# A change to a kernel

A Trainium2 kernel in Tile. Each change is traced through the code before it is run; then its result is given, and at the end why.

## The inputs

From the reference program:

~~~python
D_MODEL = 2048
BATCH = 1
SEQ = 256
DEPTH = 2
CTX_LEN = 256
GRID_W = 64
MIX_WIDTH = D_MODEL
F_GROUPS = 4
F_WIDTH = MIX_WIDTH // 4
F_GDIM = F_WIDTH // F_GROUPS
POOL_WINDOWS = (2, 4, 8, 16)
P_GROUPS = len(POOL_WINDOWS)
P_WIDTH = MIX_WIDTH // 4
P_GDIM = P_WIDTH // P_GROUPS
RET_WIDTH = MIX_WIDTH // 2
RET_HEADS = 8
RET_DK = RET_WIDTH // RET_HEADS
RET_CHUNK = 128
N_BRANCH = 3
ROPE_BASE = 10000.0
EPS = 1e-6
F_X_OFF = 0
F_G_OFF = F_X_OFF + F_WIDTH
P_X_OFF = F_G_OFF + F_WIDTH
P_G_OFF = P_X_OFF + P_WIDTH
R_Q_OFF = P_G_OFF + P_WIDTH
R_K_OFF = R_Q_OFF + RET_WIDTH
R_V_OFF = R_K_OFF + RET_WIDTH
R_G_OFF = R_V_OFF + RET_WIDTH
MG_OFF = R_G_OFF + RET_WIDTH
IN_WIDTH = MG_OFF + N_BRANCH * D_MODEL
kernel_name = "hybrid_fourier_pool_retention_dit"
_drawn_inputs = setup_inputs
def setup_inputs(seed: int = 0) -> dict:
    key = jax.random.key(seed)
    ks = jax.random.split(key, 20)
    f32 = jnp.float32
    D = D_MODEL
    def nrm(k, shape, scale):
        return jax.random.normal(k, shape, f32) * scale
    base_decay = (5.0 + jnp.arange(RET_HEADS, dtype=f32)) * math.log(2.0)
    return {
        "x": nrm(ks[0], (BATCH, SEQ, D), 1.0),
        "c": nrm(ks[1], (BATCH, D), 1.0),
        "ctx": nrm(ks[2], (BATCH, CTX_LEN, D), 1.0),
        "c_ctx": nrm(ks[3], (D,), 1.0),
        "w_ada": nrm(ks[4], (DEPTH, D, 3 * D), D ** -0.5),
        "b_ada": nrm(ks[5], (DEPTH, 3 * D), 0.01),
        "norm_g": 1.0 + nrm(ks[6], (DEPTH, D), 0.02),
        "w_in": nrm(ks[7], (DEPTH, D, IN_WIDTH), D ** -0.5),
        "w_fourier": nrm(ks[8], (DEPTH, F_GROUPS, F_GDIM, F_GDIM), F_GDIM ** -0.5),
        "w_pool": nrm(ks[9], (DEPTH, P_GROUPS, P_GDIM, P_GDIM), P_GDIM ** -0.5),
        "pool_scale": 1.0 + nrm(ks[10], (DEPTH, P_WIDTH), 0.02),
        "ret_decay_logit": base_decay[None, None, :] + nrm(ks[11], (DEPTH, 2, RET_HEADS), 0.1),
        "w_up_fourier": nrm(ks[12], (DEPTH, F_WIDTH, D), F_WIDTH ** -0.5),
        "w_up_pool": nrm(ks[13], (DEPTH, P_WIDTH, D), P_WIDTH ** -0.5),
        "w_up_ret": nrm(ks[14], (DEPTH, RET_WIDTH, D), RET_WIDTH ** -0.5),
        "w_out": nrm(ks[15], (DEPTH, D, D), D ** -0.5),
        "final_norm_g": 1.0 + nrm(ks[16], (D,), 0.02),
    }
def setup_inputs(seed=0):
    import zlib
    import numpy as np
    out = dict(_drawn_inputs(seed))
    spreads = {}
    factors = {'b_ada': 3.219, 'norm_g': 2.99, 'pool_scale': 7.593, 'final_norm_g': 2.909}
    for name, (base, spread) in spreads.items():
        noise = np.random.default_rng([zlib.crc32(name.encode()), seed]).standard_normal(out[name].shape)
        drawn = base * np.exp(spread * noise) if base else spread * noise
        out[name] = __import__('jax').numpy.asarray(drawn.astype(out[name].dtype))
    for name, factor in factors.items():
        out[name] = (out[name] * factor).astype(out[name].dtype)
    return out
~~~

## The kernel

This version passes the check below.

~~~python
import math
from collections import deque
from contextlib import ExitStack
import numpy as np
import concourse.bass as bass
import concourse.tile as tile
from concourse import mybir
from concourse._compat import with_exitstack
F32 = mybir.dt.float32
F32R = mybir.dt.float32r
BF16 = mybir.dt.bfloat16
AF = mybir.ActivationFunctionType
ALU = mybir.AluOpType
AX = mybir.AxisListType
PSUM = bass.MemoryType.PSUM
P = 128
D = 2048
KT = D // P
DEPTH = 2
NTOK = 512
SEQ = 256
HEADS = 8
DK = 128
EPS = 1e-6
QSCALE = DK ** -0.5
C_FX, C_FG, C_PX, C_PG = 0, 512, 1024, 1536
C_Q, C_K, C_V, C_RG, C_MG = 2048, 3072, 4096, 5120, 6144
V_BADA = 0
V_G = V_BADA + DEPTH * 48
V_PS = V_G + DEPTH * KT
V_C = V_PS + DEPTH * 4
V_LG = V_C + KT * 2
V_N = V_LG + DEPTH * 16
@with_exitstack
def hybrid_kernel(ctx: ExitStack, tc: tile.TileContext, a: dict, out: bass.AP):
    nc = tc.nc
    V, S, T, G = nc.vector, nc.scalar, nc.tensor, nc.gpsimd
    n_name = [0]
    def nm(s):
        n_name[0] += 1
        return f"{s}_{n_name[0]}"
    const = ctx.enter_context(tc.tile_pool(name="const", bufs=1))
    st = ctx.enter_context(tc.tile_pool(name="st", bufs=1))
    hm = ctx.enter_context(tc.tile_pool(name="hm", bufs=2 * KT))
    sm = ctx.enter_context(tc.tile_pool(name="sm", bufs=8))
    accp = ctx.enter_context(tc.tile_pool(name="accp", bufs=5, space=PSUM))
    mxp = ctx.enter_context(tc.tile_pool(name="mxp", bufs=3, space=PSUM))
    def acc():
        return accp.tile([P, 512], F32, tag="acc", name=nm("acc"))
    def mx():
        return mxp.tile([P, 512], F32, tag="mx", name=nm("mx"))
    def gen(dtype=F32):
        return gp.tile([P, 512], dtype, tag="g", name=nm("g"))
    def hmt(dtype=F32R):
        return hm.tile([P, 512], dtype, tag="hm", name=nm("hm"))
    ident = const.tile([P, P], F32, name="ident")
    vec = const.tile([P, V_N], F32, name="vec")
    nc.sync.dma_start(out=vec, in_=a["vecs"])
    nc.gpsimd.dma_start(out=ident, in_=a["c_ident"])
    cw = const.tile([P, 4], F32, name="cw")
    nc.gpsimd.dma_start(out=cw, in_=a["c_w"])
    ones = const.tile([P, P], F32, name="ones")
    V.memset(ones, 1.0)
    ones_r = const.tile([P, P], F32R, name="ones_r")
    S.activation(ones_r, ones, AF.Copy)
    epst = const.tile([P, 1], F32, name="epst")
    V.memset(epst, EPS)
    sc = const.tile([P, KT, 2], F32, name="sc")
    S.activation(sc.rearrange("p k s -> p (k s)"), vec[:, V_C:V_C + 2 * KT], AF.Silu)
    b1 = const.tile([P, DEPTH, KT], F32, name="b1")
    for l in range(DEPTH):
        o = V_BADA + 48 * l + 16
        V.tensor_scalar(b1[:, l, :], vec[:, o:o + KT], 1.0, None, op0=ALU.add)
    lg = const.tile([P, DEPTH, 2, 8], F32, name="lg")
    wst = const.tile([P, DEPTH, 2, 2, 8], F32, name="wst")
    def decay_constants():
        nlg = DEPTH * 16
        lgx = vec[:, V_LG:V_LG + nlg]
        lgf = lg.rearrange("p l d h -> p (l d h)")
        def tiny(name):
            return sm.tile([P, nlg], F32, tag="tiny", name=nm(name))
        t_abs, t_e, t_d, t_s, t_s2, t_p = (tiny("t") for _ in range(6))
        V.tensor_scalar(t_abs, lgx, -1.0, None, op0=ALU.mult)
        V.tensor_tensor(t_abs, t_abs, lgx, op=ALU.max)
        yield
        S.activation(t_e, t_abs, AF.Exp, scale=-1.0)
        yield
        V.tensor_scalar(t_d, t_e, 2.0, None, op0=ALU.add)
        V.reciprocal(t_d, t_d)
        yield
        V.tensor_tensor(t_s, t_e, t_d, op=ALU.mult)
        yield
        V.tensor_tensor(t_s2, t_s, t_s, op=ALU.mult)
        yield
        V.tensor_scalar(t_p, t_s2, 2.0 / 17.0, 2.0 / 15.0, op0=ALU.mult, op1=ALU.add)
        for c in (13, 11, 9, 7, 5, 3, 1):
            V.tensor_tensor(t_p, t_p, t_s2, op=ALU.mult)
            yield
            V.tensor_scalar(t_p, t_p, 2.0 / c, None, op0=ALU.add)
            yield
        V.tensor_tensor(t_p, t_p, t_s, op=ALU.mult)
        yield
        V.tensor_scalar(lgf, lgx, 0.0, None, op0=ALU.min)
        V.tensor_tensor(lgf, lgf, t_p, op=ALU.subtract)
        yield
        for l in range(DEPTH):
            for t in range(2):
                for d in range(2):
                    V.tensor_scalar(wst[:, l, t, d, :], lg[:, l, d, :], cw[:, 2 * t + d:2 * t + d + 1], None, op0=ALU.mult)
        wstf = wst.rearrange("p l t d h -> p (l t d h)")
        S.activation(wstf, wstf, AF.Exp)
        yield
        V.tensor_scalar(wstf, wstf, QSCALE, None, op0=ALU.mult)
    gs = [const.tile([P, KT, 2], F32, name=f"gs{l}") for l in range(DEPTH)]
    sh = [const.tile([P, KT, 2], F32, name=f"sh{l}") for l in range(DEPTH)]
    def mm3(ps, A, B, first, last):
        (ah, al), (bh, bl) = A, B
        T.matmul(ps, ah, bh, start=first, stop=False)
        T.matmul(ps, ah, bl, start=False, stop=False)
        T.matmul(ps, al, bh, start=False, stop=last)
    def wview(name, l, c0, width):
        return a[name][l].rearrange("(k p) c -> p k c", p=P)[:, :, c0:c0 + width]
    bg = deque()
    class Steps:
        def __init__(self):
            self.q, self.now, self.free = deque(), 0.0, 0.0
        def append(self, fn, gap=2.0, after=5.0):
            self.q.append((fn, gap, self.now + after))
        def passed(self, us):
            self.now += us
            while self.q and self.now >= max(self.free, self.q[0][2]):
                fn, gap, ready = self.q.popleft()
                self.free = max(self.free, ready) + gap
                fn()
        def flush(self):
            while self.q:
                self.q.popleft()[0]()
    mix = Steps()
    class Block:
        def __init__(self, wsrc, nkt, width, units, act, done, before=None, keep=None):
            self.wsrc, self.nkt, self.width, self.units, self.act, self.done = wsrc, nkt, width, units, act, done
            self.before, self.keep = before, keep
            self.ps = None
        def load(self, k0):
            if self.keep and self.keep[k0] is not None:
                return None
            raw = st.tile([P, 2, 512], F32, tag="raw", bufs=4, name=nm("raw"))
            nc.sync.dma_start(out=raw[:, :, 0:self.width], in_=self.wsrc[:, k0:k0 + 2, :])
            return raw
        def split(self, k0, raw):
            if raw is None:
                return self.keep[k0]
            if self.keep is None:
                hi = st.tile([P, 2, 512], F32R, tag="whi", bufs=3, name=nm("whi"))
                lo = st.tile([P, 2, 512], F32R, tag="wlo", bufs=3, name=nm("wlo"))
                w = self.width
                S.activation(hi[:, :, 0:w], raw[:, :, 0:w], AF.Copy)
                V.tensor_tensor(lo[:, :, 0:w], raw[:, :, 0:w], hi[:, :, 0:w].bitcast(F32), op=ALU.subtract)
                return [(hi[:, kk, :], lo[:, kk, :]) for kk in range(2)]
            parts = []
            for kk in range(2):
                hi, lo = hmt(), gen(F32R)
                S.activation(hi, raw[:, kk, :], AF.Copy)
                V.tensor_tensor(lo, raw[:, kk, :], hi.bitcast(F32), op=ALU.subtract)
                parts.append((hi, lo))
            self.keep[k0] = parts
            return parts
        def products(self, k0, w):
            last = k0 + 2 == self.nkt
            if k0 == 0:
                if self.before:
                    self.before()
                self.ps = [None] * len(self.units)
            for u, (kind, c0, t0, n) in enumerate(self.units):
                if k0 == 0:
                    self.ps[u] = acc()
                ps = self.ps[u][:, 0:n]
                for kk in range(2):
                    kt = k0 + kk
                    wh, wl = w[kk]
                    if kind == "T":
                        mm3(ps, self.act(kt, t0, P), (wh[:, c0:c0 + n], wl[:, c0:c0 + n]), kt == 0, last and kk == 1)
                    else:
                        mm3(ps, (wh[:, c0:c0 + P], wl[:, c0:c0 + P]), self.act(kt, t0, n), kt == 0, last and kk == 1)
                if last:
                    self.done(u, self.ps[u])
                mix.passed(6 * n / 2400)
    def stream(blocks):
        chunks = [(b, k0) for b in blocks for k0 in range(0, b.nkt, 2)]
        n = len(chunks)
        raws, parts = {}, {}
        def ahead(i):
            if i < n:
                raws[i] = chunks[i][0].load(chunks[i][1])
        def prepare(i):
            if i < n:
                parts[i] = chunks[i][0].split(chunks[i][1], raws.pop(i))
        for i in range(4):
            ahead(i)
        for i in range(2):
            prepare(i)
        yield
        for i in range(n):
            prepare(i + 2)
            ahead(i + 4)
            chunks[i][0].products(chunks[i][1], parts.pop(i))
            if i % 8 in (1, 3, 5, 6, 7) and bg:
                bg.popleft()()
    h = [None] * KT
    with tc.tile_pool(name="start", bufs=1) as sp:
        sc32 = sp.tile([P, KT, 32], F32, tag="sc32", name="sc32")
        V.memset(sc32, 0.0)
        V.tensor_copy(sc32[:, :, 0:2], sc)
        wada = a["w_ada"][0].rearrange("(k p) c -> p k c", p=P)
        NF = 3
        width = 512 + NF * P
        wa, w0, wsp = {}, {}, []
        def load_ada(kb):
            for i in range(2):
                for q in range(2):
                    n = 2 * kb + (i if q else 0)
                    tag, bufs = (("raw", 4) if n % 3 < 2 else ("bgraw", 2)) if i == q else (("whi", 3) if i else ("wlo", 3))
                    w = st.tile([P, 2, 512], F32, tag=tag, bufs=bufs, name=nm("wa")).rearrange("p a (b c) -> p (a b) c", c=P)
                    nc.sync.dma_start(out=w, in_=wada[:, 8 * q:8 * q + 8, i * D + kb * P:i * D + (kb + 1) * P])
                    wa[kb, i, q] = w
        def load_first(kb):
            raw = sp.tile([P, 2, width], F32, tag="w0", bufs=2, name=nm("w0"))
            nc.sync.dma_start(out=raw[:, :, 0:512], in_=wview("w_in", 0, C_V, 512)[:, kb:kb + 2, :])
            nc.sync.dma_start(out=raw[:, :, 512:], in_=wview("w_in", 0, C_RG, NF * P)[:, kb:kb + 2, :])
            w0[kb], w0[kb + 1] = raw[:, 0, :], raw[:, 1, :]
        def first_products(kb, units):
            (whi, wlo), (hh, hl) = wsp[kb], h[kb]
            first, last = kb == 0, kb == KT - 1
            for u in units:
                if u < 4:
                    ts_ = slice(u * P, (u + 1) * P)
                    mm3(v0_acc[u], (hh[:, ts_], hl[:, ts_]), (whi[:, 0:512], wlo[:, 0:512]), first, last)
                else:
                    cs_ = slice(512 + (u - 4) * P, 512 + (u - 3) * P)
                    mm3(rg_acc[u - 4], (whi[:, cs_], wlo[:, cs_]), h[kb], first, last)
        def ada(kb):
            both = mx()
            ps = both[:, 0:2 * P]
            for i in range(2):
                for kt in range(KT):
                    g4 = kt % 4
                    T.matmul(ps[32 * g4:32 * g4 + 32, i * P:(i + 1) * P], sc32[:, kt, :], wa[kb, i, kt // 8][:, kt % 8, :],
                             start=kt < 4, stop=kt >= KT - 4, tile_position=(0, 32 * g4))
            asb = sp.tile([P, 2 * P], F32, tag="asb", bufs=2, name=nm("asb"))
            V.tensor_copy(asb, ps)
            return both[:, 2 * P:], asb
        decays = decay_constants()
        load_ada(0)
        xn = []
        for t in range(4):
            src = a["ctx"] if t < 2 else a["x"]
            xt = [hmt(F32) for _ in range(4)]
            for j in range(4):
                nc.sync.dma_start(out=xt[j], in_=src[0, (t % 2) * P:(t % 2 + 1) * P, 512 * j:512 * j + 512])
            xn.append(xt)
        load_first(0)
        load_ada(1)
        xnT = sp.tile([P, KT, 512], F32, tag="xnT", name="xnT")
        def normalize(t):
            ss = sm.tile([P, 4], F32, tag="sst", name=nm("ss"))
            for j in range(4):
                junk = sp.tile([P, 512], BF16, tag="junk", bufs=2, name=nm("junk"))
                S.activation(junk, xn[t][j], AF.Square, accum_out=ss[:, j:j + 1])
            rs = sm.tile([P, 1], F32, tag="rs", name=nm("rs"))
            V.tensor_reduce(rs, ss, axis=AX.X, op=ALU.add)
            S.activation(rs, rs, AF.Sqrt, scale=1.0 / D, bias=epst)
            V.reciprocal(rs, rs)
            for j in range(4):
                V.tensor_scalar(xn[t][j], xn[t][j], rs, None, op0=ALU.mult)
        def transposed_in(t):
            for q4 in range(4):
                pt = mx() if q4 % 2 else acc()
                for i in range(4):
                    T.transpose(pt[:, i * P:(i + 1) * P], xn[t][q4][:, i * P:(i + 1) * P], ident)
                eng = V.tensor_copy if q4 == 1 else S.copy
                eng(xnT[:, 4 * q4:4 * q4 + 4, t * P:(t + 1) * P], pt.rearrange("p (k c) -> p k c", k=4))
        started = ada(0)
        for t in range(5):
            if t < 4:
                normalize(t)
            if t:
                transposed_in(t - 1)
        v0_acc = [acc() for _ in range(4)]
        rg_acc = [acc(), mx(), mx()]
        for kb in range(KT):
            if kb % 2 == 0 and kb + 2 < KT:
                load_first(kb + 2)
            if kb + 2 < KT:
                load_ada(kb + 2)
            pst, asb = started if kb == 0 else ada(kb)
            if kb:
                first_products(kb - 1, range(2))
            for i in range(2):
                T.transpose(pst[:, i * P:(i + 1) * P], asb[:, i * P:(i + 1) * P], ident)
            red = sm.tile([P, 2, 2], F32, tag="red", name=nm("red"))
            V.tensor_reduce(red, pst.rearrange("p (i g r) -> p i r g", i=2, g=4)[:, :, 0:2, :], axis=AX.X, op=ALU.add)
            V.tensor_scalar(sh[0][:, kb, :], red[:, 0, :], vec[:, V_BADA + kb:V_BADA + kb + 1], None, op0=ALU.add)
            V.tensor_scalar(gs[0][:, kb, :], red[:, 1, :], b1[:, 0, kb:kb + 1], vec[:, V_G + kb:V_G + kb + 1], op0=ALU.add, op1=ALU.mult)
            h32 = sp.tile([P, 512], F32, tag="h32", bufs=2, name=nm("h32"))
            for s in range(2):
                V.tensor_scalar(h32[:, s * SEQ:(s + 1) * SEQ], xnT[:, kb, s * SEQ:(s + 1) * SEQ],
                                gs[0][:, kb, s:s + 1], sh[0][:, kb, s:s + 1], op0=ALU.mult, op1=ALU.add)
            hh, hl = hmt(), hmt()
            S.activation(hh, h32, AF.Copy)
            V.tensor_tensor(hl, h32, hh.bitcast(F32), op=ALU.subtract)
            h[kb] = (hh, hl)
            whi = sp.tile([P, width], F32R, tag="w0h", bufs=3, name=nm("w0h"))
            wlo = sp.tile([P, width], F32R, tag="w0l", bufs=3, name=nm("w0l"))
            S.activation(whi, w0[kb], AF.Copy)
            V.tensor_tensor(wlo, w0[kb], whi.bitcast(F32), op=ALU.subtract)
            wsp.append((whi, wlo))
            if kb:
                first_products(kb - 1, range(2, 4 + NF))
            for _ in range(2):
                next(decays, None)
        first_products(KT - 1, range(4 + NF))
        for _ in decays:
            pass
    gp = ctx.enter_context(tc.tile_pool(name="gp", bufs=38))
    g = gen
    def split(src, n=512, new=gen):
        if n <= 256:
            both = new(F32R)
            hh, hl = both[:, 0:256], both[:, 256:]
        else:
            hh, hl = new(F32R), new(F32R)
        S.activation(hh[:, 0:n], src[:, 0:n], AF.Copy)
        V.tensor_tensor(hl[:, 0:n], src[:, 0:n], hh[:, 0:n].bitcast(F32), op=ALU.subtract)
        return hh, hl
    gates = {}
    def bg_chunk(l, cols, vecs, finish):
        accs, raws = {}, {}
        todo = [(ci, c0, k0) for ci, c0 in enumerate(cols) for k0 in range(0, KT, 2)]
        def load(i):
            if i < len(todo):
                _, c0, k0 = todo[i]
                raws[i] = st.tile([P, 2, 512], F32, tag="bgraw", bufs=2, name=nm("bgraw"))
                nc.gpsimd.dma_start(out=raws[i], in_=wview("w_ada", l, c0, 512)[:, k0:k0 + 2, :])
        def unit(i):
            ci, _, k0 = todo[i]
            def run():
                if i == 0:
                    load(0)
                load(i + 1)
                raw = raws.pop(i)
                for kk in range(2):
                    for v in vecs:
                        s = sc[:, k0 + kk, v:v + 1]
                        if k0 + kk == 0:
                            accs[ci, v] = st.tile([P, 512], F32, tag="bga", bufs=4, name=nm("bga"))
                            V.tensor_scalar(accs[ci, v], raw[:, kk, :], s, None, op0=ALU.mult)
                        else:
                            V.scalar_tensor_tensor(accs[ci, v], raw[:, kk, :], s, accs[ci, v], op0=ALU.mult, op1=ALU.add)
            return run
        bg.extend(unit(i) for i in range(len(todo)))
        bg.append(lambda: None)
        bg.append(lambda: mix.append(lambda: finish(accs)))
    def bg_gate(l, j, vecs):
        c0 = 2 * D + 512 * j
        def finish(accs):
            bt = g()
            nc.gpsimd.dma_start(out=bt, in_=a["b_ada"][l, c0:c0 + 512].partition_broadcast(P))
            parts = {v: split(accs[0, v]) for v in vecs}
            def total(v):
                ps = mx()
                for i, part in enumerate(parts[v]):
                    T.matmul(ps, ones_r, part, start=i == 0, stop=i == 1)
                gt = g()
                V.tensor_tensor(gt, ps, bt, op=ALU.add)
                gates[l, v, j] = gt
            for v in vecs:
                mix.append(lambda v=v: total(v))
        bg_chunk(l, [c0], vecs, finish)
    def bg_mod(l, j):
        def finish(accs):
            ps = mx()
            for i in range(2):
                for v in range(2):
                    q = 2 * i + v
                    T.matmul(ps[32 * q:32 * q + 32, :], ones[:, 0:32], accs[i, v], start=True, stop=True, tile_position=(0, 32 * q))
            sb = g()
            V.tensor_copy(sb, ps)
            def spread():
                pt = mx()
                for i in range(4):
                    T.transpose(pt[:, i * P:(i + 1) * P], sb[:, i * P:(i + 1) * P], ident)
                vw = pt.rearrange("p (k i v r) -> p k i v r", k=4, i=2, v=2)
                ks = slice(4 * j, 4 * j + 4)
                o = V_BADA + 48 * l + 4 * j
                V.tensor_tensor(sh[l][:, ks, :], vw[:, :, 0, :, 0], vec[:, o:o + 4].unsqueeze(2).to_broadcast([P, 4, 2]), op=ALU.add)
                V.tensor_tensor(gs[l][:, ks, :], vw[:, :, 1, :, 0], b1[:, l, ks].unsqueeze(2).to_broadcast([P, 4, 2]), op=ALU.add)
                og = V_G + KT * l + 4 * j
                V.tensor_tensor(gs[l][:, ks, :], gs[l][:, ks, :], vec[:, og:og + 4].unsqueeze(2).to_broadcast([P, 4, 2]), op=ALU.mult)
            mix.append(spread)
        bg_chunk(l, [512 * j, D + 512 * j], (0, 1), finish)
    xres, h1 = {}, {}
    def layer(l):
        last = l == DEPTH - 1
        tok0, ntok = (0, NTOK) if not last else (SEQ, SEQ)
        seqs = (0, 1) if not last else (1,)
        tiles = (0, 1, 2, 3) if not last else (2, 3)
        blocks = []
        def hact(kt, t0, n):
            if l == 0:
                return tuple(x[:, t0:t0 + n] for x in h[kt])
            s, o = divmod(t0, SEQ)
            return tuple(x[:, o:o + n] for x in h1[kt, s])
        def flat(tiles_):
            return lambda kt, t0, n: tuple(x[:, t0:t0 + n] for x in tiles_[kt])
        def tblock(c0, tls, done):
            blocks.append(Block(wview("w_in", l, c0, 512), KT, 512, [("T", 0, t * P, 512) for t in tls], hact, lambda u, ps: done(tls[u], ps)))
        def fblock(c0, n, done):
            blocks.append(Block(wview("w_in", l, c0, n * P), KT, n * P, [("F", i * P, tok0, ntok) for i in range(n)], hact, done))
        def start_at_block(fn):
            i = len(blocks)
            def attach():
                old = blocks[i].before
                blocks[i].before = (lambda: (old(), fn())) if old else fn
            later.append(attach)
        later = []
        def silu(ps):
            o = g()
            S.activation(o[:, 0:ntok], ps[:, 0:ntok], AF.Silu)
            return o
        def evac(ps):
            o = g()
            S.copy(o, ps)
            return o
        cst = {}
        def retention_constants():
            for n in ("rope", "dpos", "dneg", "dcr"):
                cst[n] = g()
                nc.gpsimd.dma_start(out=cst[n], in_=a["c_" + n])
        rope_r = {}
        def rope_a(src, t):
            rope4 = cst["rope"].rearrange("p (t k c) -> p t k c", t=2, k=2)
            o, r2 = src[t], g()
            pv = o.rearrange("p (h f x c) -> p h f x c", h=4, f=2, x=2)
            rv = r2.rearrange("p (h f x c) -> p h f x c", h=4, f=2, x=2)
            sv = rope4[:, t - 2, 1, :].rearrange("p (f x c) -> p f x c", f=2, x=2)
            for x in range(2):
                G.tensor_tensor(rv[:, :, :, x, :], pv[:, :, :, 1 - x, :], sv[:, :, x, :].unsqueeze(1).to_broadcast([P, 4, 2, 32]), op=ALU.mult)
            rope_r[t] = r2
        def rope_b(src, t):
            rope4 = cst["rope"].rearrange("p (t k c) -> p t k c", t=2, k=2)
            o = src[t]
            ov = o.rearrange("p (h c) -> p h c", h=4)
            V.tensor_tensor(ov, ov, rope4[:, t - 2, 0, :].unsqueeze(1).to_broadcast([P, 4, P]), op=ALU.mult)
            V.tensor_tensor(o, o, rope_r.pop(t), op=ALU.add)
        silu_r, o_r, y_r = {}, {}, {}
        def gated(hd):
            if hd in silu_r and hd in o_r:
                yt, sr = o_r.pop(hd), silu_r.pop(hd)
                def product():
                    V.tensor_tensor(yt[:, 0:ntok], yt[:, 0:ntok], sr[:, 0:ntok], op=ALU.mult)
                def parts():
                    y_r[hd] = split(yt, ntok)
                mix.append(product, gap=0.8, after=0)
                mix.append(parts, gap=0.8, after=0)
        class Half:
            def __init__(self, half):
                self.half = half
                self.v, self.k, self.q = {}, {}, {}
                self.kT, self.qT, self.st, self.dec, self.at = {}, {}, {}, {}, {}
                self.osb, self.sq = {}, {}
            def v_done(self, t, ps):
                self.v[t] = evac(ps)
            def k_done(self, t, ps):
                self.k[t] = evac(ps)
                if t == 3:
                    for t2 in (2, 3):
                        mix.append(lambda t2=t2: rope_a(self.k, t2), gap=0.8, after=2.0)
                    mix.append(lambda: self.decayed(0), gap=1.6)
                    for t2 in (2, 3):
                        mix.append(lambda t2=t2: rope_b(self.k, t2), gap=1.0)
                    mix.append(lambda: (self.state(0), self.decayed(1)), gap=1.6)
                    for hh in range(4):
                        mix.append(lambda hh=hh: self.heads_T(self.k, (0, 1, 2, 3), self.kT, hh))
                    mix.append(lambda: self.state(1))
                    if last:
                        self.queue_heads()
            def q_done(self, t, ps):
                self.q[t] = evac(ps)
                if t == 3:
                    for t2 in (2, 3):
                        mix.append(lambda t2=t2: rope_a(self.q, t2), gap=1.2, after=2.0)
                    for t2 in (2, 3):
                        mix.append(lambda t2=t2: rope_b(self.q, t2), gap=1.0)
                    for hh in range(4):
                        mix.append(lambda hh=hh: self.heads_T(self.q, tiles, self.qT, hh))
                    if not last:
                        self.queue_heads()
            def queue_heads(self):
                for hh in range(4):
                    mix.append(lambda hh=hh: self.decays_a(hh), gap=1.0)
                for hh in range(4):
                    mix.append(lambda hh=hh: self.decays_b(hh), gap=1.0)
                for hh in range(5):
                    if hh < 4:
                        mix.append(lambda hh=hh: self.scores(hh))
                    if hh:
                        mix.append(lambda hh=hh: self.attend(hh - 1))
                    if hh > 1:
                        mix.append(lambda hh=hh: self.squares(hh - 2), gap=1.0)
                mix.append(lambda: self.squares(3), gap=1.0)
                for hh in range(4):
                    mix.append(lambda hh=hh: self.norm_a(hh))
                for hh in range(4):
                    mix.append(lambda hh=hh: self.norm_b(hh))
            def heads_T(self, src, tls, dst, hd):
                n = len(tls) * P
                pt = mx()
                for i, t in enumerate(tls):
                    T.transpose(pt[:, i * P:(i + 1) * P], src[t][:, hd * P:(hd + 1) * P], ident)
                dst[hd] = g()
                S.copy(dst[hd][:, 0:n], pt[:, 0:n])
            def decayed(self, d):
                self.kd = []
                for t in range(2):
                    o = g()
                    V.tensor_tensor(o.rearrange("p (h c) -> p h c", h=4), self.k[t].rearrange("p (h c) -> p h c", h=4),
                                    wst[:, l, t, d, 4 * self.half:4 * self.half + 4].unsqueeze(2).to_broadcast([P, 4, P]), op=ALU.mult)
                    self.kd.append(o)
            def state(self, d):
                ps = mx()
                for hh in range(4):
                    c = slice(hh * P, (hh + 1) * P)
                    for t in range(2):
                        T.matmul(ps[:, c], self.kd[t][:, c], self.v[t][:, c], start=t == 0, stop=t == 1)
                self.st[d] = evac(ps)
            def decays_a(self, hh):
                hd = 4 * self.half + hh
                lf, lb = lg[:, l, 0, hd:hd + 1], lg[:, l, 1, hd:hd + 1]
                E, qd = g(), g()
                V.tensor_scalar(E, cst["dpos"], lf, None, op0=ALU.mult)
                V.scalar_tensor_tensor(E, cst["dneg"], lb, E, op0=ALU.mult, op1=ALU.add)
                S.activation(qd[:, 0:SEQ], cst["dcr"][:, 0:SEQ], AF.Exp, scale=lf)
                S.activation(qd[:, SEQ:], cst["dcr"][:, SEQ:], AF.Exp, scale=lb)
                S.activation(E, E, AF.Exp)
                self.dec[hh] = E, qd
            def decays_b(self, hh):
                E, qd = self.dec[hh]
                for jt in range(2):
                    dd = E[:, jt * 384:jt * 384 + P]
                    V.tensor_tensor(dd, dd, ident, op=ALU.add)
                q0 = SEQ - tok0
                qv = self.qT[hh][:, q0:q0 + SEQ]
                qd3 = qd.rearrange("p (d i) -> p d i", d=2)
                V.tensor_tensor(qd3, qd3, qv.unsqueeze(1).to_broadcast([P, 2, SEQ]), op=ALU.mult)
            def scores(self, hh):
                E = self.dec[hh][0]
                for s in seqs:
                    ps = mx()
                    qs = self.qT[hh][:, s * SEQ - tok0:s * SEQ - tok0 + SEQ]
                    for jt in range(2):
                        k0 = s * SEQ + jt * P
                        T.matmul(ps[:, jt * SEQ:(jt + 1) * SEQ], self.kT[hh][:, k0:k0 + P], qs, start=True, stop=True)
                    self.at[hh, s] = g()
                    V.scalar_tensor_tensor(self.at[hh, s], ps, QSCALE, E, op0=ALU.mult, op1=ALU.mult)
            def attend(self, hh):
                c = slice(hh * P, (hh + 1) * P)
                qd = self.dec.pop(hh)[1]
                po = mx()
                for s in seqs:
                    o = po[:, s * SEQ - tok0:s * SEQ - tok0 + SEQ]
                    at = self.at.pop((hh, s))
                    for jt in range(2):
                        T.matmul(o, self.v[2 * s + jt][:, c], at[:, jt * SEQ:(jt + 1) * SEQ], start=jt == 0, stop=jt == 1 and s == 0)
                    if s == 1:
                        for d in range(2):
                            T.matmul(o, self.st[d][:, c], qd[:, d * SEQ:(d + 1) * SEQ], start=False, stop=d == 1)
                osb, o2 = g(), g()
                S.copy(osb[:, 0:ntok], po[:, 0:ntok])
                self.osb[hh] = osb, o2
            def squares(self, hh):
                osb, o2 = self.osb[hh]
                G.tensor_tensor(o2[:, 0:ntok], osb[:, 0:ntok], osb[:, 0:ntok], op=ALU.mult)
                self.sq[hh] = split(o2, ntok)
            def norm_a(self, hh):
                o2 = self.osb[hh][1]
                pm = mx()
                for i, part in enumerate(self.sq.pop(hh)):
                    T.matmul(pm[:, 0:ntok], ones_r, part[:, 0:ntok], start=i == 0, stop=i == 1)
                S.activation(o2[:, 0:ntok], pm[:, 0:ntok], AF.Sqrt, scale=1.0 / DK, bias=epst)
            def norm_b(self, hh):
                osb, o2 = self.osb.pop(hh)
                V.reciprocal(o2[:, 0:ntok], o2[:, 0:ntok])
                V.tensor_tensor(osb[:, 0:ntok], osb[:, 0:ntok], o2[:, 0:ntok], op=ALU.mult)
                hd = 4 * self.half + hh
                o_r[hd] = osb
                gated(hd)
        def rg_done(hd, ps):
            silu_r[hd] = silu(ps)
            gated(hd)
        halves = [Half(0), Half(1)]
        start_at_block(retention_constants)
        for i, hf in enumerate(halves):
            if last:
                tblock(C_Q + 512 * i, tiles, hf.q_done)
                tblock(C_V + 512 * i, (0, 1, 2, 3), hf.v_done)
                tblock(C_K + 512 * i, (0, 1, 2, 3), hf.k_done)
            else:
                if i:
                    tblock(C_V + 512 * i, (0, 1, 2, 3), hf.v_done)
                tblock(C_K + 512 * i, (0, 1, 2, 3), hf.k_done)
                tblock(C_Q + 512 * i, tiles, hf.q_done)
        hd = 0 if last else len(rg_acc)
        while hd < HEADS:
            n = min(4, HEADS - hd)
            fblock(C_RG + P * hd, n, lambda i, ps, hd=hd: rg_done(hd + i, ps))
            hd += n
        merged = {}
        def branch(b, wname, nkt, y, first):
            gt = {}
            for j in range(4):
                def gate_done(i, ps, j=j):
                    o = g()
                    S.activation(o[:, 0:ntok], ps[:, 0:ntok], AF.Sigmoid)
                    gt[j, i] = o
                def up_done(i, ps, j=j):
                    o, d = gt.pop((j, i)), 4 * j + i
                    V.tensor_tensor(o[:, 0:ntok], ps[:, 0:ntok], o[:, 0:ntok], op=ALU.mult)
                    if first:
                        merged[d] = o
                    else:
                        G.tensor_tensor(merged[d][:, 0:ntok], merged[d][:, 0:ntok], o[:, 0:ntok], op=ALU.add)
                if b == 0 and j == 1:
                    start_at_block(lambda: [bg_gate(l, jj, seqs) for jj in range(4)])
                fblock(C_MG + b * D + 512 * j, 4, gate_done)
                blocks.append(Block(wview(wname, l, 512 * j, 512), nkt, 512, [("F", i * P, 0, ntok) for i in range(4)],
                                    lambda kt, t0, n: tuple(x[:, t0:t0 + n] for x in y[kt]), up_done, before=mix.flush if j == 0 else None))
        branch(2, "w_up_ret", 8, y_r, True)
        ufx, silu_f, y_f = {}, {}, {}
        ft = {}
        def fourier_constants():
            for n in ("wf", "ccsc", "cs"):
                ft[n] = g()
            nc.gpsimd.dma_start(out=ft["wf"].rearrange("p (g c) -> p g c", g=4), in_=a["w_fourier"][l].rearrange("g p c -> p g c"))
            nc.gpsimd.dma_start(out=ft["ccsc"][:, 0:2 * P], in_=a["c_ccsc"])
            nc.gpsimd.dma_start(out=ft["cs"].rearrange("p (t c) -> p t c", t=2), in_=a["c_cs"].rearrange("t p c -> p t c"))
        def fx_done(t, ps):
            ufx[t] = evac(ps)
        def channel_maps():
            wf, ccsc = ft.pop("wf"), ft.pop("ccsc")
            for i in range(2):
                ps = mx()
                T.matmul(ps, ccsc[:, i * P:(i + 1) * P], wf, start=True, stop=True)
                ft["c", i] = evac(ps)
        def positions(gi):
            ps = mx()
            for s in seqs:
                o = ps[:, s * SEQ - tok0:s * SEQ - tok0 + SEQ]
                for jt in range(2):
                    T.matmul(o, ufx[2 * s + jt][:, gi * P:(gi + 1) * P], ft["cs"][:, jt * SEQ:(jt + 1) * SEQ], start=jt == 0, stop=jt == 1)
            ft["z", gi] = g()
            S.copy(ft["z", gi][:, 0:ntok], ps[:, 0:ntok])
        def channels(gi):
            po, z = mx(), ft.pop(("z", gi))
            for s in seqs:
                o = s * SEQ - tok0
                for i, (c0, c1) in enumerate(((0, P + 1), (P + 1, SEQ))):
                    T.matmul(po[:, o + c0:o + c1], ft["c", i][:, gi * P:(gi + 1) * P], z[:, o + c0:o + c1], start=True, stop=True)
            p3 = po[:, 0:ntok].rearrange("p (s c) -> p s c", c=SEQ)
            b, y = g(), g()
            b3 = b[:, 0:len(seqs) * (P - 1)].rearrange("p (s c) -> p s c", c=P - 1)
            y3 = y[:, 0:ntok].rearrange("p (s c) -> p s c", c=SEQ)
            S.copy(b3, p3[:, :, P + 1:])
            S.copy(y3[:, :, 0:P + 1], p3[:, :, 0:P + 1])
            ft["y", gi] = y, y3, b3
        def mirrored(gi):
            y, y3, b3 = ft.pop(("y", gi))
            V.tensor_tensor(y3[:, :, P + 1:], y3[:, :, P - 1:0:-1], b3[:, :, ::-1], op=ALU.subtract)
            V.tensor_tensor(y3[:, :, 1:P], y3[:, :, 1:P], b3, op=ALU.add)
            yt = silu_f.pop(gi)
            V.tensor_tensor(yt[:, 0:ntok], y[:, 0:ntok], yt[:, 0:ntok], op=ALU.mult)
            y_f[gi] = split(yt, ntok)
        def fg_done(i, ps):
            silu_f[i] = silu(ps)
            if i == 3:
                for n in range(6):
                    if n < 4:
                        mix.append(lambda n=n: positions(n))
                    if 1 <= n < 5:
                        mix.append(lambda n=n: channels(n - 1))
                    if n > 1:
                        mix.append(lambda n=n: mirrored(n - 2), gap=1.0)
        start_at_block(fourier_constants)
        tblock(C_FX, tiles, fx_done)
        start_at_block(lambda: mix.append(channel_maps))
        fblock(C_FG, 4, fg_done)
        branch(0, "w_up_fourier", 4, y_f, False)
        upx, silu_p, y_p = {}, {}, {}
        pc = {}
        def pool_constants():
            pc["w"] = g()
            nc.gpsimd.dma_start(out=pc["w"].rearrange("p (g c) -> p g c", g=4), in_=a["w_pool"][l].rearrange("g p c -> p g c"))
        def pool_matrix(gi):
            if gi < 4:
                raw, pc[gi] = g(), g(F32R)
                nc.gpsimd.dma_start(out=raw, in_=a["c_pool"][gi])
                S.activation(pc[gi], raw, AF.Copy)
                pc["n", gi] = g()
                for s in seqs:
                    nc.gpsimd.dma_start(out=pc["n", gi][:, s * SEQ - tok0:s * SEQ - tok0 + SEQ], in_=a["c_cnt"][gi].partition_broadcast(P))
        def px_done(t, ps):
            hi, lo = g(F32R), g(F32R)
            S.activation(hi, ps, AF.Copy)
            V.tensor_tensor(lo, ps, hi.bitcast(F32), op=ALU.subtract)
            upx[t] = hi, lo
        def windows(gi):
            pool_matrix(gi + 1)
            pmat, cnt = pc.pop(gi), pc.pop(("n", gi))
            ps = mx()
            for s in seqs:
                o = ps[:, s * SEQ - tok0:s * SEQ - tok0 + SEQ]
                for jt in range(2):
                    for i, part in enumerate(upx[2 * s + jt]):
                        T.matmul(o, part[:, gi * P:(gi + 1) * P], pmat[:, jt * SEQ:(jt + 1) * SEQ], start=jt + i == 0, stop=jt + i == 2)
            V.tensor_tensor(cnt[:, 0:ntok], ps[:, 0:ntok], cnt[:, 0:ntok], op=ALU.mult)
            pc["p", gi] = cnt
        def pooled(gi):
            po = mx()
            T.matmul(po[:, 0:ntok], pc["w"][:, gi * P:(gi + 1) * P], pc.pop(("p", gi))[:, 0:ntok], start=True, stop=True)
            yt = silu_p.pop(gi)
            o = V_PS + 4 * l + gi
            V.scalar_tensor_tensor(yt[:, 0:ntok], po[:, 0:ntok], vec[:, o:o + 1], yt[:, 0:ntok], op0=ALU.mult, op1=ALU.mult)
            y_p[gi] = split(yt, ntok)
        def pg_done(i, ps):
            silu_p[i] = silu(ps)
            if i == 3:
                for n in range(5):
                    if n < 4:
                        mix.append(lambda n=n: windows(n))
                    if n:
                        mix.append(lambda n=n: pooled(n - 1))
        tblock(C_PX, tiles, px_done)
        start_at_block(lambda: (pool_constants(), pool_matrix(0)))
        fblock(C_PG, 4, pg_done)
        branch(1, "w_up_pool", 4, y_p, False)
        m, sst, rs = {}, {}, {}
        def split_merged(d):
            m[d] = split(merged.pop(d), ntok, hmt)
        def out_start():
            while bg:
                bg.popleft()()
            mix.flush()
            for d in range(KT):
                split_merged(d)
        def projected(j, t, ps):
            if l == 0:
                xin = xins.pop((j, t))
            else:
                xin = xres[t, j]
            xo = g()
            V.tensor_tensor(xo, ps, gates[l, t // 2, j], op=ALU.mult)
            V.tensor_tensor(xo, xo, xin, op=ALU.add)
            if j == 0:
                sst[t] = sm.tile([P, 4], F32, tag="sst", name=nm("sst"))
            junk = g()
            S.activation(junk, xo, AF.Square, accum_out=sst[t][:, j:j + 1])
            if j == 3:
                r = sm.tile([P, 1], F32, tag="rs", name=nm("rs"))
                V.tensor_reduce(r, sst[t], axis=AX.X, op=ALU.add)
                S.activation(r, r, AF.Sqrt, scale=1.0 / D, bias=epst)
                V.reciprocal(r, r)
                rs[t] = r
            return xo
        def project(j, tls, done, before=None, keep=None):
            blocks.append(Block(wview("w_out", l, 512 * j, 512), KT, 512, [("T", 0, t * P - tok0, 512) for t in tls],
                                flat(m), lambda u, ps: done(j, tls[u], ps), before, keep))
        if last:
            xg, fgs = {}, {}
            def final_gains():
                for j in range(4):
                    fgs[j] = g()
                    nc.gpsimd.dma_start(out=fgs[j], in_=a["final_norm_g"][512 * j:512 * j + 512].partition_broadcast(P))
            def done(j, t, ps):
                xo = projected(j, t, ps)
                V.tensor_tensor(xo, xo, fgs[j], op=ALU.mult)
                xg[t, j] = xo
                if j == 3:
                    for j in range(4):
                        if j % 2:
                            S.activation(xg[t, j], xg[t, j], AF.Copy, scale=rs[t])
                        else:
                            V.tensor_scalar(xg[t, j], xg[t, j], rs[t], None, op0=ALU.mult)
                        nc.sync.dma_start(out=out[0, (t - 2) * P:(t - 1) * P, 512 * j:512 * j + 512], in_=xg[t, j])
            project(0, tiles, done, before=lambda: (out_start(), final_gains()))
            project(1, tiles, done)
            project(2, tiles, done)
            kept = {k0: None for k0 in range(0, KT, 2)}
            project(3, (2,), done, keep=kept)
            project(3, (3,), done, keep=kept)
        else:
            xins, xn_, xT = {}, {}, {}
            def transposed(j, s, c2):
                o = g()
                pt = mx()
                for c in range(2):
                    for t in range(2):
                        cc = 2 * c2 + c
                        T.transpose(pt[:, (2 * c + t) * P:(2 * c + t + 1) * P], xn_[2 * s + t, j][:, cc * P:(cc + 1) * P], ident)
                S.copy(o, pt)
                xT[s, 2 * j + c2] = o
            def row_scale(s):
                ps = mx()
                for t in range(2):
                    rb = g()[:, 0:P]
                    V.tensor_scalar(rb, ones, rs[2 * s + t], None, op0=ALU.mult)
                    T.matmul(ps[:, t * P:(t + 1) * P], rb, ident, start=True, stop=True)
                xT[s] = g()
                S.copy(xT[s][:, 0:SEQ], ps[:, 0:SEQ])
                xts[s, 0] = scaled(s, 0)
            def scaled(s, kt):
                xt = xT[s, kt // 2][:, (kt % 2) * SEQ:(kt % 2 + 1) * SEQ]
                G.tensor_tensor(xt, xt, xT[s][:, 0:SEQ], op=ALU.mult)
                return xt
            def next_h(s, kt):
                if kt + 1 < KT:
                    xts[s, kt + 1] = scaled(s, kt + 1)
                xt = xts.pop((s, kt))
                S.activation(xt, xt, AF.Identity, scale=gs[1][:, kt, s:s + 1], bias=sh[1][:, kt, s:s + 1])
                h1[kt, s] = split(xt, SEQ, hmt)
            xts = {}
            def load_x(j, tls):
                for t in tls:
                    xins[j, t] = g()
                    src = a["ctx"] if t < 2 else a["x"]
                    nc.gpsimd.dma_start(out=xins[j, t], in_=src[0, (t % 2) * P:(t % 2 + 1) * P, 512 * j:512 * j + 512])
            def done(j, t, ps):
                xo = projected(j, t, ps)
                xn_[t, j] = xo
                if t >= 2:
                    xres[t, j] = xo
                if t % 2:
                    s = t // 2
                    for c2 in range(2):
                        mix.append(lambda c2=c2: transposed(j, s, c2))
                    if j == 3:
                        mix.append(lambda: row_scale(s))
                        for kt in range(KT):
                            mix.append(lambda kt=kt: next_h(s, kt), gap=1.2)
            for j in range(3):
                project(j, (0, 1, 2, 3), done, before=lambda j=j: ((out_start() if j == 0 else None), load_x(j, (0, 1, 2, 3))))
            project(3, (2, 3), done, before=lambda: load_x(3, (2, 3)))
            project(3, (0, 1), done, before=lambda: load_x(3, (0, 1)))
        for fn in later:
            fn()
        return blocks, halves, rg_done
    blocks0, halves0, rg_done0 = layer(0)
    blocks1, _, _ = layer(1)
    for j in range(4):
        bg_mod(1, j)
    run = stream(blocks0 + blocks1)
    next(run)
    for t in range(4):
        halves0[0].v_done(t, v0_acc[t])
    for i, ps in enumerate(rg_acc):
        rg_done0(i, ps)
    for _ in run:
        pass
def _constants():
    f = np.float32
    n = np.arange(SEQ, dtype=np.float64)
    ang = 2 * np.pi * np.outer(n, n) / SEQ
    cs = np.concatenate([np.cos(ang)[:, 0:P + 1], np.sin(ang)[:, 1:P]], 1) / math.sqrt(SEQ)
    c = np.arange(P, dtype=np.float64)
    angc = 2 * np.pi * np.outer(c, c) / P
    ccsc = np.concatenate([np.cos(angc), -np.sin(angc)], 1) / math.sqrt(P)
    pool, cnt = np.zeros((4, SEQ, SEQ)), np.zeros((4, SEQ))
    for gi, w in enumerate((2, 4, 8, 16)):
        for i in range(SEQ):
            lo, hi = max(i - w // 2, 0), min(i + w // 2, SEQ)
            pool[gi, lo:hi, i] = 1.0
            pool[gi, i, i] -= hi - lo
            cnt[gi, i] = 1.0 / (hi - lo)
    nf = DK // 4
    inv = 10000.0 ** (-np.arange(nf) / nf)
    rope = np.zeros((2, P, 2, P))
    for t in range(2):
        pos = t * P + np.arange(P)
        for half, q in enumerate((pos // 64, pos % 64)):
            an = q[:, None] * inv[None]
            for x in range(2):
                o = half * 64 + x * 32
                rope[t, :, 0, o:o + 32] = np.cos(an)
                rope[t, :, 1, o:o + 32] = np.sin(an) * (1 if x else -1)
    j = np.arange(P)[:, None, None] + P * np.arange(2)[None, :, None]
    diff = (np.arange(SEQ)[None, None, :] - j).astype(np.float64)
    dcr = np.broadcast_to(np.concatenate([n + 1, SEQ - n])[None], (P, 2 * SEQ))
    p = np.arange(P)
    w = np.stack([SEQ - 1 - p, p, SEQ - 1 - P - p, P + p], 1)
    made = {
        "c_ident": np.eye(P),
        "c_cs": cs.reshape(2, P, SEQ),
        "c_ccsc": ccsc,
        "c_pool": pool.reshape(4, 2, P, SEQ).transpose(0, 2, 1, 3).reshape(4, P, 2 * SEQ),
        "c_cnt": cnt,
        "c_rope": rope.transpose(1, 0, 2, 3).reshape(P, 4 * P),
        "c_dpos": np.maximum(diff, 0).reshape(P, 2 * SEQ),
        "c_dneg": np.maximum(-diff, 0).reshape(P, 2 * SEQ),
        "c_dcr": dcr,
        "c_w": w,
    }
    return {k: np.ascontiguousarray(v, dtype=f) for k, v in made.items()}
_DIRECT = ["x", "ctx", "w_ada", "b_ada", "w_in", "w_fourier", "w_pool", "w_up_fourier", "w_up_pool", "w_up_ret", "w_out", "final_norm_g"]
def kernel(**inputs):
    import concourse.bacc as _bacc
    from concourse.bass_utils import run_bass_kernel_spmd as _run
    i = {k: np.asarray(v) for k, v in inputs.items()}
    def cols(v):
        return [np.ascontiguousarray(r.reshape(-1, P).T) for r in v]
    vecs = np.concatenate(
        cols(i["b_ada"]) + cols(i["norm_g"]) + cols(i["pool_scale"])
        + [np.stack([i["c_ctx"].reshape(KT, P).T, i["c"][0].reshape(KT, P).T], axis=2).reshape(P, 2 * KT)]
        + [np.broadcast_to(i["ret_decay_logit"].reshape(1, -1), (P, DEPTH * 16))],
        axis=1,
    )
    arrays = {k: np.ascontiguousarray(i[k]) for k in _DIRECT}
    arrays["vecs"] = np.ascontiguousarray(vecs)
    arrays.update(_constants())
    nc = _bacc.Bacc("TRN2", target_bir_lowering=False, num_devices=1)
    feed, aps = {}, {}
    for name, v in arrays.items():
        feed[f"in_{name}_dram"] = v
        aps[name] = nc.dram_tensor(f"in_{name}_dram", v.shape, mybir.dt.from_np(v.dtype), kind="ExternalInput").ap()
    o = nc.dram_tensor("out_0_dram", (1, SEQ, D), F32, kind="ExternalOutput").ap()
    with tile.TileContext(nc) as tc:
        with tc.manual_schedule():
            hybrid_kernel(tc, aps, o)
    r = _run(nc, [feed], core_ids=[0])
    return r.results[0]["out_0_dram"]
~~~

## The check

Each version is built for the chip and then run in the instruction-level simulator with its race detector on. The run must end, and the outputs must be finite and agree with the reference within bounds. A version can fail by a data race, a semaphore race, a deadlock, NaN or inf, wrong values, a read of memory that it has not written, or a refusal by the build. The simulator fills memory that was never written with NaN and refuses most reads of bytes that still belong to an earlier tile. Tile gives a tile its slot at its first write; tiles of one tag take their slots in the order in which the code first writes them, while other ready work may be reordered; a deadlock over slots is found when the kernel is built. The race detector takes semaphore waits and drains, with what follows from them, as order. Queue order serves between TensorE's matmuls and transposes, except in the row-tile case below; on another engine it does not order a compute instruction's write after an earlier compute instruction's read, whatever the distance. It also counts as data races, when nothing orders them, two engines on one PSUM bank and 32-partition quadrant, reads included; two matmuls from different row tiles of one tiling mode into one bank and quadrant; and two Pool instructions in which different Q7 cores both read or both write the same 16 partitions, the cores being counted from each operand's start partition. A wait on an engine's compute instruction covers its earlier compute instructions. Most reads of SBUF or PSUM bytes last written under another tensor's name are refused, padding included.

## Change 1, to the kernel above

~~~diff
--- before.py
+++ after.py
@@ -321,7 +321,7 @@
         first_products(KT - 1, range(4 + NF))
         for _ in decays:
             pass
-    gp = ctx.enter_context(tc.tile_pool(name="gp", bufs=38))
+    gp = ctx.enter_context(tc.tile_pool(name="gp", bufs=34))
     g = gen
     def split(src, n=512, new=gen):
         if n <= 256:
~~~

### Trace

1. The diff has one hunk: pool `gp` goes from `bufs=38` to `bufs=34`. Every `gen()`/`g()` tile uses tag `"g"`, shape [P, 512], 2048 bytes per partition. The affected buffers are those slots only. PSUM pools, other tags, shapes, indices and operands are untouched.

2. Space: four slots fewer give back 8192 bytes per partition. Growth is negative, so no build space question arises.

3. Question: do more than 34 `g` tiles need to be held at once? The sequence in which tiles are made follows `stream`, `mix` and `bg`, so chunks of layer 0 are numbered first. K0, Q0, V1, K1, Q1 and two RG blocks are 7 × 8 = 56 chunks. Branch 2 adds 4 × (8 + 4) = 48, reaching 104. FX is 104-111 and FG is 112-119. Branch 0 has `nkt` 4 in its up blocks, so 8 + 2 chunks per j: 120-159. PX is 160-167, PG is 168-175, and branch 1 starts at 176.

4. Branch 2, last trip: 12 `merged` tiles, 4 `gt` tiles and 16 tiles of `y_r` (two for each of 8 heads) make 32. `up_done` stores the gate tile itself as `merged[d] = o`, so no new slot is taken. This fits in 34.

5. Background gates: `if b == 0 and j == 1` starts `bg_gate` at chunk 130. Pops occur where `i % 8 in (1, 3, 5, 6, 7)`. One `bg_gate` is 8 units, an empty step and the append of `finish`: ten pops. For gate 0 these fall at 131, 133, 134, 135, 137, 139, 141, 142, 143, 145. A unit passes 6*512/2400 = 1.28 us, or 5.12 us per chunk, and `after=5.0`, so `finish` runs at the end of chunk 146 and `total(0)` at the end of 147.

6. At that `total(0)`: 16 `merged` + `gt`? `merged` has been complete since branch 2, so 16 + 8 `y_f` + 4 gate tiles of branch 0 j=2 + `bt` + 4 split parts + the new `gt` = 34. It fits with nothing spare. `total(1)` follows after two parts are done with, at 33.

7. Gate 1: ten pops at 147, 149, 150, 151, 153, 155, 157, 158, 159, 161. Its `finish` runs in chunk 162 and its totals by about 164. `gates[l, v, j] = gt` keeps two tiles for each j until `projected` reads them in the w_out blocks. Four persistent gate tiles therefore exist before PX ends at 167. Gate 2 has its `finish` appended only at 177.

8. Pool branch, in order of first writes. `px_done` at chunk 167 makes `hi, lo` for four tiles: 8 tiles, last read by `windows`. At chunk 168 `pool_constants` makes `pc["w"]`, and `pool_matrix(0)` makes `raw`, `pc[0]` and `pc["n", 0]`; `raw` ends with its activation. Held: 16 `merged` + 4 gates + 8 `upx` + 3 = 31.

9. At chunk 175, `pg_done(i, ps)` calls `silu` for i = 0..3, each with a new `g()`. Counts are 32, 33, 34, and 35 for the last. With 38 slots this fits, and `windows(0)` then peaks at 37 with `raw` and `pc[1]`. With 34, the fourth silu finds no free slot.

10. Question: can ready work ahead of it free enough? The `windows(0)` matmuls need only `pc[0]`, `upx` and a `mx` bank, so if reordered they free `pc[0]`; silu 3 takes it. Held is again 34. `raw` of `pool_matrix(1)` comes next. `pc["n", 0]` becomes `pc["p", 0]` in place and could be freed after the `pooled(0)` matmul; `raw` then takes that slot. Held: 16 + 4 + 8 + 1 + 4 + 1 = 34. Now `S.activation(pc[gi], raw, AF.Copy)` needs a slot for `pc[1]` while `raw` is its own source.

11. Remaining holders at that point: `upx` needs `windows(1)` to `windows(3)`, which need `pc[1]`. `w` needs the later `pooled` calls. Silu tiles feed `split(yt, ntok)`, whose outputs are new `g` tiles written after `pc[1]`. `merged` is added to only by later gate tiles. Gates wait for w_out. No holder can finish without the blocked write, so even the favourable reordering closes into a cycle.

12. Ranking: no changed operand, data dependency or bank gives another fault first. The slot cycle in layer 0's pool branch, between the fourth silu and `pc[1]`, does not depend on simulated timing, since `mix` and `bg` positions are fixed while the code is built. The forecast is a deadlock over tag `"g"` found at build.

Verdict before the run: it deadlocks (chance of passing: 3 in 100).

### Result

The version deadlocked.

~~~text
DeadlockException: Deadlock detected!
Tile g_1352_8526 (needed by I-8528, InstDMACopy from kernel.py::705) is waiting for a slot of tag 'g' of pool 'gp' (bufs=34); all of that tag's slots are held by g_1190_7455, g_1201_7490, g_1277_8045, g_1286_8078, g_1298_8176, g_1299_8177, g_1300_8186, g_1301_8187, g_1302_8196, g_1303_8197, g_1304_8206, g_1305_8207, g_1310_8222, g_1313_8228, g_1342_8473, g_1343_8481, g_1344_8489, g_1345_8497, g_755_4380, g_756_4388, g_757_4396, g_758_4404, g_812_4804, g_813_4812, g_814_4820, g_815_4828, g_865_5218, g_866_5226, g_867_5234, g_868_5242, g_926_5659, g_927_5667, g_928_5675, g_929_5683.
Tile raw_1380_8672 (needed by I-8673, InstDMACopy from kernel.py::148) is waiting for a slot of tag 'raw' of pool 'st' (bufs=4); all of that tag's slots are held by raw_1341_8465, raw_1348_8503, raw_1359_8554, raw_1373_8625.
If the tiles on a line above must be live at the same time, raise bufs= for their tag or give some of them another tag.
  line 933, in kernel: with tile.TileContext(nc) as tc:
~~~

## Trying a fix

Steps 8 to 11 found this: `g_1352_8526` waits while 16 `merged`, 4 `gates`, 8 `upx`, 4 silus, `pc["w"]` and `pc["n", 0]` hold all 34. Early gates are movable. Layer 1's retention, Fourier and pool peaks also exceed 34, so silus and `merged` need relief.

~~~diff
--- before.py
+++ after.py
@@ -461,6 +461,6 @@
                 def parts():
                     y_r[hd] = split(yt, ntok)
-                mix.append(product, gap=0.8, after=0)
-                mix.append(parts, gap=0.8, after=0)
+                product()
+                parts()
         class Half:
             def __init__(self, half):
@@ -620,5 +620,5 @@
             for j in range(4):
                 def gate_done(i, ps, j=j):
-                    o = g()
+                    o = hmt(F32) if first and last else g()
                     S.activation(o[:, 0:ntok], ps[:, 0:ntok], AF.Sigmoid)
                     gt[j, i] = o
@@ -630,5 +630,5 @@
                     else:
                         G.tensor_tensor(merged[d][:, 0:ntok], merged[d][:, 0:ntok], o[:, 0:ntok], op=ALU.add)
-                if b == 0 and j == 1:
+                if b == 1 and j == 3:
                     start_at_block(lambda: [bg_gate(l, jj, seqs) for jj in range(4)])
                 fblock(C_MG + b * D + 512 * j, 4, gate_done)
@@ -749,4 +749,5 @@
             while bg:
                 bg.popleft()()
+                mix.flush()
             mix.flush()
             for d in range(KT):
~~~

Layer 0's pool branch loses four gate tiles, matching the four lost slots. Flushing after each `bg` step keeps `bga` within 4. Immediate gating lowers layer 1's decay peak from 38 to 34. Its `merged` takes 16 `hm` slots left by `h1[kt, 0]`, reaching exactly 32 with `h1[kt, 1]`, and relieves Fourier and pool. No space is added. The main risk is the exact fits: 34 in both decay phases, and pool matrices that rely on matmuls releasing earlier ones. Chance of passing: 80 in 100.

The patched version passed the check.

The run confirms that the four hunks together, with `bufs=34` kept, build and pass; the patched version was not run on a chip. The patch cures the fault. No run tested the immediate gating, the `hm` placement or the added flush alone, so the counts behind them rest on the code alone. The holders that the try lists are those of the message; step 10 had put `raw` in the place of `pc["n", 0]`. Most overlap of the gate work with branches 0 and 1 is given up. A start at branch 1's j = 0 is another place, not run here.

## Why change 1 failed

A tile's slot comes free only after its last use, read or write, and first writes under one tag keep code order. The check states the second rule, and the message gives the write that waits and the 34 holders. That write is the `raw` DMA in `pool_matrix(1)`: after the fourth silu, `g_1345`, chunk 176 names `whi`, `wlo`, `raw_1348` and three `acc` tiles before `windows(0)` runs, so the next name, 1352, is that of `raw`. It feeds `pc[1]`, needed by `windows(1)`. The matmul of `pooled(0)` is the last reader of `pc["n", 0]`, and its `mx` tile is first written only after that of `windows(1)`. Before the change, 38 slots covered the 37 that `windows(0)` reaches.

On a chip. The build stops while the instructions are being ordered, so no program exists and nothing reaches a chip.

The trace in hindsight. The forecast was right. Step 9 decided it: 31 tiles before the silus, 35 with the fourth, 37 in `windows(0)`; these recount correctly.

Step 10 is false in "could be freed after the `pooled(0)` matmul; `raw` then takes that slot". The append order is `windows(0)`, `windows(1)`, `pooled(0)`, and `pc["n", 0]`, named `g_1313`, is still a holder, so the write that waits is `raw` itself, one step before `pc[1]`.

The step's count with `raw` among the 34, and its closing claim that `pc[1]` is the write that waits, fall with it. The earlier part of step 10 holds: `pc[0]` is freed, the fourth silu takes its slot, and 34 tiles remain. The result settles the doubt about that reordering, and the holders agree with the four gate tiles of step 7. The patched version starts those gates later and passes.

To carry over. When a shared tag's `bufs` is lowered, count the tiles live at each phase, including long-lived ones such as `merged` and the gates. Then follow the queued order of the steps to see whether any holder can be released before the next first write.
